# A change to a kernel

A Trainium2 kernel in raw Bass. Each change is traced through the code before it is run; then its result is given, and at the end why.

## The inputs

From the reference program:

~~~python
D_MODEL = 2048
BATCH = 1
SEQ = 256
DEPTH = 1
CHUNK = 64
HEAD_DIM = 64
N_HEADS_SWA = 16
N_KV_SWA = 4
N_HEADS_FOX = 16
WINDOW = 128
WINDOW_CHUNKS = WINDOW // CHUNK
Q_BLOCK = 128
ROPE_THETA = 10000.0
D_FF = 5632
CONV_W = 3
EPS = 1e-5
NEG_INF = -1e30
MIX_WIDTH = (N_HEADS_SWA + N_HEADS_FOX) * HEAD_DIM
SWA_Q = N_HEADS_SWA * HEAD_DIM
SWA_KV = N_KV_SWA * HEAD_DIM
FOX_W = N_HEADS_FOX * HEAD_DIM
IN_SPLITS = (SWA_Q, SWA_KV, SWA_KV, FOX_W, FOX_W, FOX_W, N_HEADS_FOX)
IN_WIDTH = SWA_Q + 2 * SWA_KV + 3 * FOX_W + N_HEADS_FOX
kernel_name = "hymba_swa_sink_fox_convffn"
_drawn_inputs = setup_inputs
def setup_inputs(seed: int = 0) -> dict:
    key = jax.random.key(seed)
    ks = jax.random.split(key, 14)
    f32 = jnp.float32
    x = jax.random.normal(ks[0], (BATCH, SEQ, D_MODEL), f32)
    norm_mix = 1.0 + 0.02 * jax.random.normal(ks[1], (DEPTH, D_MODEL), f32)
    w_in = jax.random.normal(ks[2], (DEPTH, D_MODEL, IN_WIDTH), f32) * D_MODEL ** -0.5
    sinks = 0.5 * jax.random.normal(ks[3], (DEPTH, N_HEADS_SWA), f32)
    b_f = jax.random.uniform(ks[4], (DEPTH, N_HEADS_FOX), f32, 1.0, 5.0)
    w_o = jax.random.normal(ks[5], (DEPTH, MIX_WIDTH, D_MODEL), f32) * MIX_WIDTH ** -0.5
    norm_ffn = 1.0 + 0.02 * jax.random.normal(ks[6], (DEPTH, D_MODEL), f32)
    w_up = jax.random.normal(ks[7], (DEPTH, D_MODEL, 2 * D_FF), f32) * D_MODEL ** -0.5
    conv_w = jax.random.normal(ks[8], (DEPTH, CONV_W, 2 * D_FF), f32) * CONV_W ** -0.5
    conv_b = 0.01 * jax.random.normal(ks[9], (DEPTH, 2 * D_FF), f32)
    w_down = jax.random.normal(ks[10], (DEPTH, D_FF, D_MODEL), f32) * D_FF ** -0.5
    norm_final = 1.0 + 0.02 * jax.random.normal(ks[11], (D_MODEL,), f32)
    return {"x": x, "norm_mix": norm_mix, "w_in": w_in, "sinks": sinks, "b_f": b_f,
            "w_o": w_o, "norm_ffn": norm_ffn, "w_up": w_up, "conv_w": conv_w,
            "conv_b": conv_b, "w_down": w_down, "norm_final": norm_final}
def setup_inputs(seed=0):
    import zlib
    import numpy as np
    out = dict(_drawn_inputs(seed))
    spreads = {}
    factors = {'norm_mix': 5.78, 'sinks': 8.0, 'norm_ffn': 3.85, 'conv_b': 8.0, 'norm_final': 2.909}
    for name, (base, spread) in spreads.items():
        noise = np.random.default_rng([zlib.crc32(name.encode()), seed]).standard_normal(out[name].shape)
        drawn = base * np.exp(spread * noise) if base else spread * noise
        out[name] = __import__('jax').numpy.asarray(drawn.astype(out[name].dtype))
    for name, factor in factors.items():
        out[name] = (out[name] * factor).astype(out[name].dtype)
    return out
~~~

## The kernel

This version passes the check below. Parts that the changes do not touch are left out, as marked.

~~~python
import numpy as np
import concourse.bass as bass
from concourse import mybir
from contextlib import ExitStack
F32 = mybir.dt.float32
R32 = mybir.dt.float32r
ALU = mybir.AluOpType
ACT = mybir.ActivationFunctionType
AX = mybir.AxisListType
P = 128
D = 2048
S = 256
KB = D // P
MT = S // P
HD = 64
# ... lines 16 to 20 left out
QSCALE = HD ** -0.5
# ... lines 22 to 34 left out
GROUPS = D // 512
DOWN_TILES = FB // 2
T_QUAD = 8
QUAD_TILES = 16
VALUE_TILES = tuple(range(12, 16))
T_WO = T_QUAD + QUADS * QUAD_TILES
PAIRS = KB // 2
T_UP = T_WO + GROUPS * PAIRS
UP_TILES = 8
T_DOWN = T_UP + UP_PAIRS * 2 * UP_TILES
OUT_CUTS = (0, 512, 1024, 1536, D)
LAST = RING
SUM_KT = tuple(range(4, 14))
PLAIN_KT = tuple(kt for kt in range(DOWN_TILES) if kt not in SUM_KT)
SUMS_AFTER = ((9, 10, 11, 13, 14, 15, 17, 18, 19, 20), (4, 5, 7, 8, 9, 10, 12, 13, 14, 15))
EXTRA = 2
COMBINE = {0: (0,), 1: (1, 2), 2: (3,), 3: (4,)}
A11, A21, A12, A22 = (0, 0), (0, 1), (1, 0), (1, 1)
S2, S4, S3, S1 = range(4)
def down_plan():
# ... lines 55 to 61 left out
DOWN = down_plan()
DOWN_END = len(DOWN)
T_END = T_DOWN + DOWN_END
# ... lines 65 to 111 left out
class Steps:
    def __init__(self, eng, sem):
        self.eng, self.sem, self.base, self.k, self.i, self.per = eng, sem, 0, 0, 0, 0
# ... lines 115 to 120 left out
    def done(self, ins):
        ins.then_inc(self.sem, 1)
        self.k += 1
    def wait(self):
        self.eng.wait_ge(self.sem, self.i * self.per + (self.base + self.k))
# ... lines 126 to 134 left out
def program(nc, x, norm_mix, w_in, sinks, b_f, w_o, norm_ffn, w_up, conv_w, conv_b, w_down, norm_final,
            ident_c, tri_c, mask_b_c, cos_c, sin_c, out):
    ctx = ExitStack()
    with ctx:
# ... lines 139 to 142 left out
        def sem(name):
            return ctx.enter_context(nc.semaphore(name))
# ... lines 145 to 147 left out
        nat = sb("nat", [P, MT, D])
# ... lines 149 to 210 left out
        gfin = sb("gfin", [P, D])
# ... lines 212 to 223 left out
        z_gain = sb("z_gain", [P, MT, 512])
# ... lines 225 to 227 left out
        pj = ps("pj", [P, 4, 512])
# ... lines 229 to 236 left out
        p5, p6, p7, p8 = tr_ps[:, 1], pj[:, 0], pj[:, 1], pj[:, 3]
        d_w = [sem(f"d_w{i}") for i in range(RING + EXTRA)]
        t_done = [sem(f"t_done{i}") for i in range(2)]
        tsum_s = sem("tsum_s")
        d_x = [sem(f"d_x{i}") for i in range(4)]
        d_id, d_nrm, d_cnv, d_cst, d_tab, d_gf, d_out = (sem(n) for n in (
            "d_id", "d_nrm", "d_cnv", "d_cst", "d_tab", "d_gf", "d_out"))
        hi_done, lo_done, mm_done = sem("hi_done"), sem("lo_done"), sem("mm_done")
        hi_part, lo_part = sem("hi_part"), sem("lo_part")
        act_step, dve_step, pool_step = sem("act_step"), sem("dve_step"), sem("pool_step")
        cst_t, cst_c = sem("cst_t"), sem("cst_c")
        x_t, xhi, xlo = sem("x_t"), sem("xhi"), sem("xlo")
        d_bias = sem("d_bias")
        vf_s, trig_s = sem("vf_s"), sem("trig_s")
        half_s, kq_s, evac_d, evac_a = sem("half_s"), sem("kq_s"), sem("evac_d"), sem("evac_a")
        ones_s = sem("ones_s")
        rms1_root, rms1_done, diag_done, rms1_ps, r1b_done = (sem(n) for n in (
            "rms1_root", "rms1_done", "diag_done", "rms1_ps", "r1b_done"))
        f_abs, f_ln, nlf_s, fcum_ps, fcum_s, nft_ps, nft_s, nft_out, bias_s = (sem(n) for n in (
            "f_abs", "f_ln", "nlf_s", "fcum_ps", "fcum_s", "nft_ps", "nft_s", "nft_out",
            "bias_s"))
        tri_s, kta_s, swap_s, krope_s, nsink_s, quad_s, fq_s = (sem(n) for n in (
            "tri_s", "kta_s", "swap_s", "krope_s", "nsink_s", "quad_s", "fq_s"))
        va_s, never_s, sa_s, sf_s, maxa_s, expa_s, read_s, negmax_s, exp_s, proba_s, prob_s = (sem(n) for n in (
            "va_s", "never_s", "sa_s", "sf_s", "maxa_s", "expa_s", "read_s", "negmax_s", "exp_s", "proba_s", "prob_s"))
        pt_s, d_pa, d_pf, pv_s, mixhi_s, mixlo_s = (sem(n) for n in ("pt_s", "d_pa", "d_pf", "pv_s", "mixhi_s", "mixlo_s"))
        y_s, yturn_s, yhi_s, ylo_s, ysq_s, y2_tot, y2_root, r2_s, r2_out, d_r2 = (sem(n) for n in (
            "y_s", "yturn_s", "yhi_s", "ylo_s", "ysq_s", "y2_tot", "y2_root", "r2_s", "r2_out", "d_r2"))
        d_y = [sem(f"d_y{i}") for i in range(2)]
        pad_s, moved_s, moved_d, u_s, c0_s, conv_s, silu_s, gated_s, ghi_s, glo_s = (sem(n) for n in (
            "pad_s", "moved_s", "moved_d", "u_s", "c0_s", "conv_s", "silu_s", "gated_s", "ghi_s", "glo_s"))
        s_fp, shi_s, slo_s, first_s, comb_s = (sem(n) for n in (
# ... lines 269 to 274 stand in the diff
        r2_dram = nc.dram_tensor("r2_dram", (MT, SIDE, BLOCK), F32).ap()
        win = w_in[0].rearrange("(t c p) n -> t p c n", p=P, c=4)
        wo = w_o[0].rearrange("(t c p) n -> t p c n", p=P, c=2)
        wup = w_up[0].rearrange("(t c p) n -> t p c n", p=P, c=2)
        wdn = w_down[0].rearrange("(t c p) n -> t p c n", p=P, c=2)
        def narrow(t, slot):
            return t[:, slot, 0:TILE].rearrange("p (c n) -> p c n", c=4)
# ... lines 282 to 292 left out
        rows = flat[:, D:D + 5 * P].rearrange("p (j n) -> p j n", j=5)
# ... lines 294 to 305 left out
        ss3 = small[:, 8:16].rearrange("p (m g) -> p m g", m=2)
        part3 = small[:, 16:18]
        root3 = small[:, 18:20]
        r3 = small[:, 20:22]
# ... lines 310 to 320 left out
        def _(sp):
            def load_x(c):
                for m in range(MT):
                    sp.dma_start(nat[:, m, c * 512:(c + 1) * 512],
                                 x[0, m * P:(m + 1) * P, c * 512:(c + 1) * 512]).then_inc(d_x[c], 16)
            def load(t, slot, dst, src):
                sp.wait_ge(lo_done, t - (RING - 1))
                sp.dma_start(dst, src).then_inc(d_w[slot], 16)
            def blocks_out(part, q, landed):
                c0, n = quarters[part]
                sp.wait_ge(pt_s, q * 3 + (part + 1))
                for a in range(SIDE):
                    sp.dma_start(flat[:, c0 + a * n * BLOCK:c0 + (a + 1) * n * BLOCK],
                                 prob_t[a * BLOCK:(a + 1) * BLOCK, c0:c0 + n * P].rearrange("p (b x) -> p b x", b=SIDE)).then_inc(landed, 16)
# ... lines 335 to 344 left out
            for kt in range(4):
                va_slot, ka_slot = 2 * kt % RING, (2 * kt + 1) % RING
                if kt == 0:
                    load_x(0)
                    sp.dma_start(rows[0:KB, 0], norm_mix.rearrange("a (b p) -> (a b) p", p=P)).then_inc(d_nrm, 16)
                if 2 * kt >= RING:
                    sp.wait_ge(lo_done, 2 * kt - (RING - 1))
                sp.dma_start(with_gates(raw, va_slot)[:, :, 0:256], win[kt][:, :, COL_VA:COL_VA + 256]).then_inc(d_w[va_slot], 16)
                sp.dma_start(with_gates(raw, va_slot)[:, :, 256:VA_COLS], win[kt][:, :, COL_F:COL_F + NH]).then_inc(d_w[va_slot], 16)
                if 2 * kt >= RING:
                    sp.wait_ge(lo_done, 2 * kt + 1 - (RING - 1))
                sp.dma_start(narrow(raw, ka_slot), win[kt][:, :, COL_KA:COL_KA + 256]).then_inc(d_w[ka_slot], 16)
                if kt < 3:
                    load_x(kt + 1)
            for dst, src in ((cos_t[:], cos_c), (sin_t[:], sin_c), (tri_f[:], tri_c), (mask_b[:], mask_b_c)):
                sp.dma_start(dst, src).then_inc(d_tab, 16)
            def quad(j, attend):
                for n, col in enumerate((COL_QA, COL_KF, COL_QF, COL_VF)):
                    load_unit(j, n, j * 256 + col, attend)
                    if n == 2:
                        sp.wait_ge(nft_out, 16)
                        sp.wait_ge(fcum_s, 1)
                        sp.wait_ge(trig_s, 2)
                        sp.dma_start(key_bias[:, bass.ds(j * 4, 4), P:384],
                                     nft_dram[bass.ds(j * 4, 4)].partition_broadcast(P)).then_inc(d_bias, 16)
            quad(0, False)
            with sp.Fori(1, QUADS) as j:
                quad(j, True)
            def y_out(s):
                if s in WO_LAST:
                    n = WO_LAST.index(s)
                    sp.wait_ge(yturn_s, n + 1)
                    for a in range(SIDE):
                        c0 = n % 2 * 1024 + a * 256
                        sp.dma_start(flat[:, c0:c0 + 256],
# ... lines 380 to 393 left out
            with sp.Fori(1, UP_PAIRS) as j:
                up_loads(j, False)
            for t, (g, kind, part, kt) in enumerate(DOWN):
                if t < RING:
                    sp.wait_ge(lo_done, T_DOWN + t - (RING - 1))
                elif raw_before(t):
                    sp.wait_ge(lo_done, T_DOWN + raw_before(t)[-1] + 1)
                else:
                    sp.wait_ge(glo_s, UP_PAIRS)
                dst = down_raw(t)[:, 0:TILE]
                if kind == "plain" or part == 0:
                    sp.dma_start(dst.rearrange("p (c n) -> p c n", c=2),
                                 wdn[kt][:, :, (2 * g + part) * 512:(2 * g + part + 1) * 512]).then_inc(d_w[raw_slot(t)], 16)
                elif part == 1:
                    sp.dma_start(dst[:, 512:TILE], wdn[kt][:, 1, (2 * g + 1) * 512:(2 * g + 2) * 512]).then_inc(d_w[raw_slot(t)], 16)
                else:
                    j = sums_index(t - part)
                    sp.wait_ge(tsum_s, j + 1)
                    sp.dma_start(dst, (t13_dram, t42_dram)[part - 2][j]).then_inc(d_w[raw_slot(t)], 16)
            for m in range(MT):
                for k in (1, 0, 2, 3):
                    if k == 0 and m == 1:
                        continue
                    if k == 0:
                        sp.wait_ge(fin_a, 1)
                    else:
                        sp.wait_ge(fin_d, 3 * m + k)
                    cols = slice(OUT_CUTS[k], OUT_CUTS[k + 1])
                    sp.dma_start(out[0, m * P:(m + 1) * P, cols], nat[:, m, cols]).then_inc(d_out, 16)
            sp.wait_ge(d_out, 128)
        @block.gpsimd
        def _(pool):
            pool.memset(ones[:], 1.0).then_inc(ones_s, 1)
            pool.wait_ge(d_x[1], 32)
            for j in range(3):
                pool.dma_start(rows[0:2 * FB, 1 + j], conv_w[0, j].rearrange("(b p) -> b p", p=P)).then_inc(d_cnv, 16)
# ... lines 430 to 437 left out
            def one_at_a_time(turn, step, i):
                if 5 * turn + step > 0:
                    pool.wait_ge(t_done[i], 16 * (5 * turn + step))
                pool.wait_ge(mm_done, turn_tile(turn, 2 * step + i))
# ... lines 442 to 447 left out
            def weight_sums(turn):
# ... lines 449 to 458 left out
                for i in range(2):
# ... lines 460 to 462 left out
                    pool.dma_start(t13_dram[j].rearrange("p (c n) -> p c n", c=2), w[:, :, right],
                                   accum_op=ALU.add).then_inc(t_done[i], 16)
                for i in range(2):
                    j = 2 * turn + i
                    one_at_a_time(turn, 3, i)
                    pool.dma_start(t42_dram[j, :, 512:TILE], t13_dram[j, :, 0:512], accum_op=ALU.add).then_inc(t_done[i], 16)
                for i in range(2):
                    j = 2 * turn + i
                    one_at_a_time(turn, 4, i)
                    pool.dma_start(t42_dram[j, :, 0:512], t42_dram[j, :, 512:TILE], accum_op=ALU.add).then_inc(t_done[i], 16)
# ... lines 473 to 493 left out
            pool.wait_ge(z_s, 8)
            pool.dma_start(gfin[:], norm_final.partition_broadcast(P)).then_inc(d_gf, 16)
        @block.scalar
        def _(act):
            act.dma_start(ident[:], ident_c).then_inc(d_id, 16)
            act.dma_start(rows[KB:2 * KB, 0], norm_ffn.rearrange("a (b p) -> (a b) p", p=P)).then_inc(d_nrm, 16)
            st = Steps(act, act_step)
            def split_hi(t, slot, paired=False):
                act.wait_ge(d_w[slot], (t - slot) * (16 // RING) + (48 if slot % 2 == 0 else 16))
                act.wait_ge(mm_done, t - (RING - 1))
                if paired:
                    ins = act.activation(side_by_side(slot)[:, :, 0], narrow(raw, slot), ACT.Copy)
                else:
                    ins = act.activation(hi[:, slot, 0:TILE], raw[:, slot, 0:TILE], ACT.Copy)
                ins.then_inc(hi_done, 1)
            def split_hi_early(t):
                slot, n = t % RING, SLOT if t % 2 == 0 else TILE
                act.wait_ge(d_w[slot], (t // RING + 1) * (32 if t % 2 == 0 else 16))
                if t >= RING:
                    act.wait_ge(mm_done, t - (RING - 1))
                act.activation(hi[:, slot, 0:n], raw[:, slot, 0:n], ACT.Copy).then_inc(hi_done, 1)
            def split_hi_part(t, c):
                act.wait_ge(d_w[t], 32)
                ins = act.activation(with_gates(hi, t)[:, c], with_gates(raw, t)[:, c], ACT.Copy)
                ins.then_inc(hi_done if c == 3 else hi_part, 1)
            def input_hi(c):
                act.wait_ge(x_t, c // 2 + 1)
                act.activation(act_hi[:, c], x_banks[c][:, 0:S], ACT.Copy, scale=g1[:, c:c + 1]).then_inc(xhi, 1)
            def square(m):
                for c in range(4):
                    act.wait_ge(d_x[c], 32)
                if m > 0:
                    st.wait()
                st.done(act.activation(flat[:, 0:D], nat[:, m, :], ACT.Square, accum_out=ss1[:, m:m + 1]))
            act.wait_ge(cst_t, 1)
            act.activation(cst[:, 0:2 * KB], pj[:, 3, 0:2 * KB], ACT.Copy).then_inc(cst_c, 1)
# ... lines 530 to 557 left out
            def cross_half(pair, dst):
                act.activation(dst[:], pj[:, 2 * pair:2 * pair + 2, S:2 * S], ACT.Copy).then_inc(half_s, 1)
            def values():
                act.activation(vf[:, 0], pj[:, 2, S:2 * S], ACT.Copy, scale=r1c[:, 0:1])
                act.activation(vf[:, 1], pj[:, 3, S:2 * S], ACT.Copy, scale=r1c[:, 1:2]).then_inc(evac_a, 1)
            act.wait_ge(pad_s, 1)
            st.wait()
            act.activation(root1, ss1, ACT.Sqrt, bias=eps, scale=1.0 / D).then_inc(rms1_root, 1)
            split_hi(T_QUAD, 0)
            act.wait_ge(rms1_done, 1)
            act.wait_ge(mm_done, T_QUAD - 1)
# ... lines 569 to 575 left out
            st.wait()
            act.activation(fg[:, 3], fg[:, 2], ACT.Ln, bias=1.0).then_inc(f_ln, 1)
            act.wait_ge(mm_done, T_QUAD)
            cross_half(1, rope_a)
            act.wait_ge(rms1_ps, 1)
            act.activation(r1b[:], sc_ps[:, 0, 0:S], ACT.Copy).then_inc(r1b_done, 1)
            def attention(s, q):
                if s == SOFTMAX:
                    act.wait_ge(maxa_s, q + 1)
                    for i in range(8):
                        act.activation(prob_a[:, i], sc_a[:, i], ACT.Exp, bias=stat_a[:, 0, i:i + 1],
                                       accum_out=stat_a[:, 1, i:i + 1])
                    act.activation(stat_a[:, 3], stat_a[:, 2], ACT.Exp).then_inc(expa_s, 1)
                if s in ACT_EXP:
                    p = ACT_EXP[s]
                    act.wait_ge(negmax_s, q * 2 + (p + 1))
                    for t, (c0, c1) in enumerate(((0, 128), (128, 384))):
                        for h in range(2):
                            pr = prob_f[:, p, h, c0:c1]
                            ins = act.activation(pr, pr, ACT.Exp, bias=stat_f[:, p, 0, 2 * t + h:2 * t + h + 1],
                                                 accum_out=stat_f[:, p, 1, 2 * t + h:2 * t + h + 1])
                    ins.then_inc(exp_s, 1)
                if s == EVACUATE:
                    for n, chunk in enumerate((0, 8)):
                        act.wait_ge(pv_s, q * 2 + (n + 1))
                        act.activation(mix_hi[:, bass.ds(q * 2 + chunk, 2), :].rearrange("p a n -> p (a n)"), tr_ps[:, n],
                                       ACT.Copy).then_inc(mixhi_s, 1)
            def quad(j, attend):
                for s in range(QUAD_TILES):
                    if s in (8, 12):
                        act.wait_ge(mm_done, j * QUAD_TILES + (T_QUAD + s))
# ... lines 607 to 613 left out
                    if s == 4:
                        act.wait_ge(mm_done, j * QUAD_TILES + (T_QUAD + 4))
# ... lines 616 to 625 left out
                    elif s == 2:
                        act.wait_ge(krope_s, 1)
                        for h in range(2):
                            for e in range(2):
                                act.activation(kta[h * 64:h * 64 + 64, e::2, :], qa[e * 64:e * 64 + 64],
                                               ACT.Copy).then_inc(kta_s, 1)
                    elif s == 1:
                        act.wait_ge(nft_ps, 1)
                        act.activation(nft[:].rearrange("p (m b i) -> p m i b", m=MT, b=SIDE),
                                       sc_ps[0:NH, 1, 0:S].rearrange("p (m i b) -> p m i b", m=MT, b=SIDE),
                                       ACT.Copy).then_inc(nft_s, 1)
                        act.wait_ge(fcum_ps, 1)
                        act.activation(fcum[:].rearrange("p a n -> p (a n)"), tr_ps[:, 0, 0:MT * NH], ACT.Copy,
                                       scale=-1.0).then_inc(fcum_s, 1)
                        act.wait_ge(evac_a, 1)
                        act.activation(va[0:64, 1], va[64:128, 0], ACT.Copy).then_inc(va_s, 1)
                        act.activation(va[64:128, 1], va[0:64, 2], ACT.Copy).then_inc(va_s, 1)
                        act.wait_ge(cst_t, 2)
                        act.activation(cst[:, 2 * KB:384], tr_ps[:, 1, 128:480], ACT.Copy).then_inc(cst_c, 1)
# ... lines 645 to 647 left out
                    if s == 15:
                        act.wait_ge(mm_done, j * QUAD_TILES + (T_QUAD + 16))
# ... lines 650 to 653 left out
            def y_squares(n):
                if n > 0:
                    act.wait_ge(ysq_s, MT * n)
                for m in range(MT):
                    act.wait_ge(y_s, 2 * n + m + 1)
                    act.activation(ysq[:, m], nat[:, m, n * 512:(n + 1) * 512], ACT.Square,
                                   accum_out=ss2[:, m, n:n + 1]).then_inc(ysq_s, 1)
            def y_hi_turned(n):
                act.wait_ge(d_y[n % 2], (n // 2 + 1) * PARTS_Y)
                for b in range(4):
                    k = 4 * n + b
                    act.activation(act_hi[:, k].rearrange("p (a x) -> p a x", a=SIDE), y_turned[n % 2][:, b], ACT.Copy, scale=g2[:, k:k + 1]).then_inc(yhi_s, 1)
# ... lines 666 to 672 left out
            def root_of_squares(s):
                if s == 1:
                    act.wait_ge(y2_tot, 1)
                    act.activation(root2, tot2, ACT.Sqrt, bias=eps, scale=1.0 / D).then_inc(y2_root, 1)
# ... lines 677 to 683 left out
            def move_blocks(j, v, first, last, tiles_done):
                act.wait_ge(mm_done, tiles_done)
                if not (isinstance(j, int) and 2 * j + v == 0):
                    act.wait_ge(u_s, step_of(j, v, 2, 0))
                for i in range(first, last):
                    a, b = divmod(i, SIDE)
                    rows = up_banks[v][a * BLOCK:(a + 1) * BLOCK].rearrange("p m (w b i) -> p m w b i", w=4, b=SIDE)[:, :, :, b]
                    ins = act.activation(moved[b * BLOCK:(b + 1) * BLOCK, :, a % 2, a // 2::2].rearrange("p w m i -> p m w i"), rows, ACT.Copy)
                return ins
            def conv_first(j, v, pair):
# ... lines 694 to 696 left out
                for w in range(2 * pair, 2 * pair + 2):
                    act.activation(conv_o[:, v, w], ub[:, w, 2:S + 2], ACT.Identity, scale=tap(2, j * 4 + (w + v * FB)),
# ... lines 699 to 703 left out
            def gated_hi(j):
                act.wait_ge(gated_s, j + 1)
                act.activation(g_hi[:, bass.ds(j * 4, 4), :].rearrange("p a n -> p (a n)"),
                               conv_o[:, 1].rearrange("p w n -> p (w n)"), ACT.Copy).then_inc(ghi_s, 1)
# ... lines 708 to 714 left out
            def up_step(j, v, first):
                for s in range(UP_TILES):
# ... lines 717 to 721 left out
                    elif not first:
# ... lines 723 to 734 left out
            def squares(n):
                if n > 0:
                    act.wait_ge(zsq_s, n)
                for m in range(MT):
                    act.wait_ge(z_s, 2 * n + (m + 5))
                    ins = act.activation(z_gain[:, m], nat[:, m, n * 512:(n + 1) * 512], ACT.Square,
                                         accum_out=ss3[:, m, n:n + 1])
                ins.then_inc(zsq_s, 1)
            def down_hi(t):
                slot = t % RING
                g, kind, part, kt = DOWN[t]
                c0 = 512 if kind == "sums" and part == 1 else 0
                act.wait_ge(d_w[raw_slot(t)], slot_loads(t))
                act.wait_ge(mm_done, T_DOWN + t - (RING - 1))
                act.activation(hi[:, slot, c0:TILE], down_raw(t)[:, c0:TILE], ACT.Copy).then_inc(hi_done, 1)
            def sums_hi(q):
                act.wait_ge(s_fp, 4 * q + 4)
                act.activation(s_hi[:, q], sums[:, 0:384], ACT.Copy)
                act.activation(g_hi[:, 2 * SUM_KT[q], P:2 * P], sums[:, 384:512], ACT.Copy).then_inc(shi_s, 1)
            last_step = (UP_PAIRS - 1, 1)
            half = SIDE * SIDE // 2
            for t in range(DOWN_END):
                if t == 6:
                    act.activation(small[:, 24:25], eps, ACT.Sqrt)
                if t + LEAD < DOWN_END:
# ... lines 760 to 772 left out
                for g in range(2):
                    if t == SUMS_END[g]:
                        act.wait_ge(mm_done, T_DOWN + SUMS_END[g])
                        if g == 0:
                            act.wait_ge(slo_s, len(SUM_KT))
                        act.activation(sums_of[g], p1, ACT.Copy).then_inc(first_s, 1)
                if t == SUMS_END[1]:
                    squares(0)
                if t == SUMS_END[1] + 1:
                    squares(1)
                if t == SUMS_END[1] + 3:
# ... lines 784 to 791 stand in the diff
                act.wait_ge(z_rms, m + 4)
                act.activation(nat[:, m, 0:OUT_CUTS[1]], nat[:, m, 0:OUT_CUTS[1]], ACT.Copy,
                               scale=r3[:, m:m + 1]).then_inc(fin_a, 1)
            act.wait_ge(fin_a, 2)
            act.dma_start(out[0, P:2 * P, 0:OUT_CUTS[1]], nat[:, 1, 0:OUT_CUTS[1]]).then_inc(d_out, 16)
        @block.vector
        def _(dve):
            st = Steps(dve, dve_step)
            def split_lo(t, slot, paired=False):
                dve.wait_ge(hi_done, t + 1)
                if paired:
                    both = side_by_side(slot)
                    dve.tensor_tensor(both[:, :, 1], narrow(raw, slot), both[:, :, 0].bitcast(F32),
                                      ALU.subtract).then_inc(lo_done, 1)
# ... lines 806 to 817 left out
            def input_lo(c):
                dve.wait_ge(xhi, c + 1)
                dve.scalar_tensor_tensor(act_lo[:, c], x_banks[c][:, 0:S], g1[:, c:c + 1],
                                         act_hi[:, c].bitcast(F32), ALU.mult, ALU.subtract).then_inc(xlo, 1)
            dve.memset(small[:, 92:93], 0.0).then_inc(z_s, 4)
# ... lines 823 to 840 left out
            dve.tensor_scalar(nsink[:], nsink[:], -1.0, None, ALU.mult).then_inc(nsink_s, 1)
# ... lines 842 to 849 left out
            for m in range(MT):
                dve.tensor_scalar(diag[:, m], ident[:], r1c[:, m:m + 1], None, ALU.mult).then_inc(diag_done, 1)
            dve.wait_ge(d_tab, 64)
            dve.tensor_copy(tri[:], tri_f[:]).then_inc(tri_s, 1)
            def join_halves(pair, dst, n):
                dve.wait_ge(half_s, n)
                dve.tensor_tensor(dst[:], dst[:], pj[:, 2 * pair:2 * pair + 2, 0:S], ALU.add).then_inc(evac_d, 1)
                dve.wait_ge(evac_d, n)
            def rope(dst, scale):
                st.done(dve.scalar_tensor_tensor(rope_a[:], rope_a[:], scale,
                                                 cos_r[:].unsqueeze(1).broadcast_to([P, 2, S]), ALU.mult, ALU.mult))
                st.done(dve.tensor_tensor(swap[:], swap[:], sin_r[:].unsqueeze(1).broadcast_to([P, 2, S]), ALU.mult))
                st.wait()
                return dve.tensor_tensor(dst[:], rope_a[:], swap[:], ALU.add)
            split_lo(T_QUAD, 0)
            dve.wait_ge(evac_a, 1)
            for m in range(MT):
                st.done(dve.scalar_tensor_tensor(fg[:, 0, m], pj[:, m, 256:VA_COLS], r1c[:, m:m + 1],
                                                 bf_b[:], ALU.mult, ALU.add))
            st.wait()
            dve.scalar_tensor_tensor(fg[:, 1], fg[:, 0], -1.0, fg[:, 0], ALU.mult, ALU.max).then_inc(f_abs, 1)
            st.done(dve.tensor_scalar(fg[:, 4], fg[:, 0], 0.0, None, ALU.min))
# ... lines 872 to 874 left out
            st.wait()
            st.done(dve.tensor_tensor(fg[:, 5], fg[:, 3], fg[:, 4], ALU.subtract))
            st.wait()
# ... lines 878 to 882 left out
            dve.tensor_tensor(cos_r[:], cos_t[:], r1b[:], ALU.mult).then_inc(trig_s, 1)
            dve.tensor_tensor(sin_r[:], sin_t[:], r1b[:], ALU.mult).then_inc(trig_s, 1)
            dve.wait_ge(trig_s, 2)
            def turn_quarters(part):
                c0, n = quarters[part]
                rows = flat[:, c0:c0 + n * P].rearrange("p (k b i) -> p b k i", k=n, b=SIDE)
                cols = prob_t[:, c0:c0 + n * P].rearrange("p (b k i) -> p b k i", k=n, b=SIDE)
                dve.transpose(cols, rows).then_inc(pt_s, 1)
            def attention(s, q):
                if s == SOFTMAX:
# ... lines 893 to 895 left out
                    st.done(dve.tensor_reduce(stat_a[:, 0], sc_a, AX.X, ALU.max, negate=True))
                    st.wait()
                    st.done(dve.tensor_tensor(stat_a[:, 0], stat_a[:, 0], nsv, ALU.min))
                    st.wait()
# ... lines 900 to 916 left out
                if s == DVE_NORM_A:
                    dve.wait_ge(expa_s, q + 1)
                    st.done(dve.tensor_tensor(stat_a[:, 1], stat_a[:, 1], stat_a[:, 3], ALU.add))
                    st.wait()
                    st.done(dve.reciprocal(stat_a[:, 4], stat_a[:, 1]))
                    st.wait()
                    dve.tensor_tensor(prob_a, prob_a, stat_a[:, 4].unsqueeze(2).broadcast_to([P, 8, P]),
                                      ALU.mult).then_inc(proba_s, 1)
# ... lines 925 to 932 left out
                if s in DVE_NORM:
# ... lines 934 to 936 left out
                    st.wait()
# ... lines 938 to 952 left out
            def quad(j, attend):
                for s in range(QUAD_TILES):
                    if s in (8, 12):
                        pair, dst, scale = (1, kf, 1.0) if s == 8 else (0, qf, QSCALE)
                        join_halves(pair, dst, j * 3 + (3 if s == 8 else 4))
                        dve.scalar_tensor_tensor(dst[:], dst[:], scale, r1b[:].unsqueeze(1).broadcast_to([P, 2, S]), ALU.mult,
                                                 ALU.mult).then_inc(kq_s, 1)
# ... lines 960 to 977 left out
                    if s == BIAS:
# ... lines 979 to 982 left out
                        dve.tensor_tensor(kb[:, :, 2 * P:384], kb[:, :, 2 * P:384], mask, ALU.add).then_inc(bias_s, 1)
# ... lines 984 to 1034 left out
            def scale_rows():
                st.wait()
                for pair in range(2):
                    rows = ub[:, 2 * pair:2 * pair + 2, 2:S + 2]
                    dve.tensor_tensor(rows, rows, r2b[:].unsqueeze(1).broadcast_to([P, 2, S]), ALU.mult).then_inc(u_s, 1)
            def conv_rest(j, v, pair):
# ... lines 1041 to 1044 left out
                st.wait()
                for w in range(2 * pair, 2 * pair + 2):
                    dve.scalar_tensor_tensor(conv_o[:, v, w], ub[:, w, 0:S], tap(0, j * 4 + (w + v * FB)),
                                             conv_o[:, v, w], ALU.mult, ALU.add).then_inc(conv_s, 1)
            def gate(j):
                dve.wait_ge(silu_s, j + 1)
                dve.wait_ge(conv_s, j * 8 + 8)
                dve.tensor_tensor(conv_o[:, 1], conv_o[:, 0], conv_o[:, 1], ALU.mult).then_inc(gated_s, 1)
# ... lines 1053 to 1092 left out
            def down_lo(t):
                slot = t % RING
                g, kind, part, kt = DOWN[t]
                c0 = 512 if kind == "sums" and part == 1 else 0
# ... lines 1097 to 1099 left out
            def add_values(q):
# ... lines 1101 to 1105 left out
                dve.tensor_tensor(whole[:], g_hi[:, blocks].rearrange("p b n -> p (b n)").bitcast(F32),
                                  g_lo[:, blocks].rearrange("p b n -> p (b n)").bitcast(F32), ALU.add).then_inc(s_fp, 1)
# ... lines 1108 to 1114 left out
                dve.tensor_tensor(sums[:, 0:P], sums[:, 2 * P:3 * P], whole[:, 3 * P:4 * P], ALU.add).then_inc(s_fp, 1)
# ... lines 1116 to 1122 left out
            def combine(g, step):
                whole, sums = wholes[g], sums_of[g]
                c11, c21, c12, c22 = [nat[:, m, (2 * g + n) * 512:(2 * g + n + 1) * 512] for n in range(2) for m in range(2)]
                if step == 0:
                    dve.wait_ge(mm_done, T_DOWN + SUMS_END[g])
                    dve.tensor_tensor(c11, p2, c11, ALU.add).then_inc(comb_s, 1)
                    dve.tensor_tensor(c21, p4, c21, ALU.add).then_inc(comb_s, 1)
# ... lines 1130 to 1135 left out
                if step == 1:
                    dve.wait_ge(comb_s, 8 * g + 1)
                    dve.tensor_tensor(c11, c11, sums[:], ALU.add).then_inc(z_s, 1)
                    dve.wait_ge(comb_s, 8 * g + 3)
                    dve.wait_ge(z_s, 4 * g + 5)
                    dve.tensor_tensor(sums[:], whole[:], p7, ALU.subtract).then_inc(comb_s, 1)
                if step == 2:
                    dve.tensor_tensor(c12, c12, whole[:], ALU.add).then_inc(comb_s, 1)
                    dve.wait_ge(comb_s, 8 * g + 4)
                    dve.tensor_tensor(c21, c21, sums[:], ALU.subtract).then_inc(z_s, 1)
                if step == 3:
                    dve.wait_ge(comb_s, 8 * g + 4)
                    dve.tensor_tensor(c22, c22, sums[:], ALU.add).then_inc(comb_s, 1)
                    dve.wait_ge(comb_s, 8 * g + 5)
                    dve.tensor_tensor(c12, p5, c12, ALU.add).then_inc(comb_s, 1)
                if step == 4:
                    dve.wait_ge(comb_s, 8 * g + 6)
                    dve.tensor_tensor(c22, p5, c22, ALU.add).then_inc(comb_s, 1)
            def make_z(n, m):
                cols = nat[:, m, n * 512:(n + 1) * 512]
                dve.tensor_tensor(cols, (p3, p8)[m], cols, ALU.add).then_inc(z_s, 1)
            def gain(n):
                dve.wait_ge(zsq_s, n + 1)
                for m in range(MT):
                    ins = dve.tensor_tensor(nat[:, m, n * 512:(n + 1) * 512], nat[:, m, n * 512:(n + 1) * 512],
                                            gfin[:, n * 512:(n + 1) * 512], ALU.mult)
# ... lines 1162 to 1168 left out
            dve.wait_ge(mm_done, T_DOWN)
            for t in range(DOWN_END):
# ... lines 1171 to 1178 left out
                if t + LEAD < DOWN_END:
# ... lines 1180 to 1193 left out
                if t == GROUP_END[0]:
                    dve.wait_ge(mm_done, T_DOWN + GROUP_END[0])
                    dve.wait_ge(comb_s, 8)
                    for m in range(MT):
                        make_z(1, m)
# ... lines 1199 to 1201 left out
                if t == SUMS_END[1] + 5:
                    gain(1)
                if t == SUMS_END[1] + 6:
                    gain(2)
                if t == SUMS_END[1] + 7:
                    dve.tensor_reduce(small[:, 26:28], ss3[:, :, 0:3], AX.X, ALU.add).then_inc(z_tot, 1)
# ... lines 1208 to 1218 stand in the diff
                st.wait()
                for c0, c1 in zip(OUT_CUTS[1:3], OUT_CUTS[2:4]):
                    dve.tensor_scalar(nat[:, m, c0:c1], nat[:, m, c0:c1], r3[:, m:m + 1], None, ALU.mult).then_inc(fin_d, 1)
                dve.wait_ge(zsq_s, 4 + m)
                dve.tensor_scalar(nat[:, m, 3 * 512:D], z_gain[:, m], r3[:, m:m + 1], None, ALU.mult).then_inc(fin_d, 1)
        @block.tensor
        def _(pe):
            pe.wait_ge(ones_s, 1)
            def warm(count):
                for n in range(count):
                    pe.matmul(pj[:, 2, 0:P], ones[:], ones[:], start=True, stop=True)
            warm(WARM)
            pe.wait_ge(d_id, 16)
            def turn_x_pair(pr):
                pe.wait_ge(d_x[pr // 2], 32)
                for c in (2 * pr, 2 * pr + 1):
                    if c >= 4:
                        pe.wait_ge(xlo, c - 3)
                    for m in range(MT):
                        ins = pe.transpose(x_banks[c][:, m * P:(m + 1) * P], nat[:, m, c * P:(c + 1) * P], ident[:])
# ... lines 1239 to 1254 left out
            def features(t, slot, pair, kt, first):
# ... lines 1256 to 1266 left out
                ins.then_inc(mm_done, 1)
            def tokens(t, slot, kt, first, scores_ready):
# ... lines 1269 to 1282 left out
                ins.then_inc(mm_done, 1)
            def values_and_gates(kt):
# ... lines 1285 to 1299 left out
                ins.then_inc(mm_done, 1)
# ... lines 1301 to 1323 left out
            def scores_a():
                for g, chunks, keys in ((0, (0, 3), (0, 128)), (1, (1, 2), (0, 64))):
                    for p in range(2):
                        for c in range(2):
                            for h in range(2):
                                half, c0 = slice(h * HD, (h + 1) * HD), g * 256 + p * P
                                n = 64 if chunks[c] == 0 else P
                                dst = sc_ps[c * 64:c * 64 + 64, h, c0:c0 + P].rearrange("q (b i) -> q i b", b=SIDE)
# ... lines 1332 to 1425 left out
            for s, (n, pair) in enumerate(WO_ORDER):
# ... lines 1427 to 1449 left out
                ins.then_inc(mm_done, 1)
                attention(s + NEXT, QUADS - 1)
            def up_step(j, v, first):
                if not first:
                    pe.wait_ge(moved_s, step_of(j, v, 1, -1))
                elif v == 1:
                    pe.wait_ge(y_s, MT * GROUPS)
                for s in range(UP_TILES):
# ... lines 1458 to 1470 left out
                    ins.then_inc(mm_done, 1)
# ... lines 1472 to 1479 left out
            def down_plain(t):
                g, kind, half, kt = DOWN[t]
                wh, wl = wide(hi, t % RING), wide(lo, t % RING)
                banks = ((p2, p4), (p3, p8))[half]
# ... lines 1484 to 1494 left out
            def down(t, tiles):
                g, kind, half, kt = DOWN[t]
                for c in range(2):
                    for m in tiles:
                        b, cols = 2 * kt + c, slice(m * P, (m + 1) * P)
                        bank = ((p2, p4), (p3, p8))[half][m]
# ... lines 1501 to 1503 left out
            def down_sums(t):
# ... lines 1505 to 1518 left out
                elif part == 1:
                    hi2(p3, *s_part(S4), wh[:, 1], start=q == 0)
                elif part == 2:
# ... lines 1522 to 1530 left out
                elif part == 1:
                    ins = lo1(p3, s_part(S4)[0], wl[:, 1])
                elif part == 2:
# ... lines 1534 to 1539 left out
            for t in range(DOWN_END - LAST):
# ... lines 1541 to 1545 left out
                if DOWN[t][1:3] == ("sums", 0) and kt == SUM_KT[0]:
# ... lines 1547 to 1549 left out
                    else:
                        pe.wait_ge(comb_s, 8)
                        pe.wait_ge(z_s, 8)
                if g == 0 and kind == "sums" and part == 1:
                    pe.wait_ge(slo_s, SUM_KT.index(kt) + 1)
                if kind == "plain":
                    ins = down_plain(t)
                else:
                    ins = down_sums(t)
                ins.then_inc(mm_done, 1)
            for m in range(MT):
# ... lines 1561 to 1566 stand in the diff
    pos = np.arange(S)
    inv = (1.0 / (np.float32(10000.0) ** (np.arange(HD // 2, dtype=np.float32) * np.float32(2.0 / HD)))).astype(np.float32)
    ang = (pos.astype(np.float32)[None, :] * inv[:, None]).astype(np.float32)
    cos, sin = np.cos(ang).astype(np.float32), np.sin(ang).astype(np.float32)
    tri = np.triu(np.ones((P, P), np.float32))
    q, k = np.arange(P)[:, None], np.arange(S)[None, :]
    def mask(valid):
        both = np.concatenate([valid(q, k[:, :P]), valid(q + P, k)], axis=1)
# ... lines 1575 to 1583 left out
def kernel(**inputs):
# ... lines 1585 to 1591 left out
    result = nc.dram_tensor("result", (1, S, D), F32, kind="ExternalOutput").ap()
    program(nc, *args, result)
    return run_bass_kernel_spmd(nc, [arrays], core_ids=[0]).results[0]["result"]
~~~

## The check

Each version is built for the chip and then run in the instruction-level simulator with its race detector on. The run must end, and the outputs must be finite and agree with the reference within bounds. A version can fail by a data race, a semaphore race, a deadlock, NaN or inf, wrong values, a read of memory that it has not written, or a refusal by the build. The simulator fills memory that was never written with NaN and refuses most reads of bytes that still belong to an earlier tile. The race detector takes semaphore waits and drains, with what follows from them, as order. Queue order serves between TensorE's matmuls and transposes, except in the row-tile case below; on another engine it does not order a compute instruction's write after an earlier compute instruction's read, whatever the distance. It also counts as data races, when nothing orders them, two engines on one PSUM bank and 32-partition quadrant, reads included; two matmuls from different row tiles of one tiling mode into one bank and quadrant; and two Pool instructions in which different Q7 cores both read or both write the same 16 partitions, the cores being counted from each operand's start partition. A wait on an engine's compute instruction covers its earlier compute instructions. Most reads of SBUF or PSUM bytes last written under another tensor's name are refused, padding included.

## Change 1, to the kernel above

~~~diff
--- before.py
+++ after.py
@@ -269,6 +269,7 @@
             "s_fp", "shi_s", "slo_s", "first_s", "comb_s"))
         z_s, zsq_s, z_tot, z_root, z_rms, fin_a, fin_d, part_s, last_s = (sem(n) for n in (
             "z_s", "zsq_s", "z_tot", "z_root", "z_rms", "fin_a", "fin_d", "part_s", "last_s"))
+        seeded_s = sem("seeded_s")
         t13_dram = nc.dram_tensor("t13_dram", (TSUMS, P, TILE), F32).ap()
         t42_dram = nc.dram_tensor("t42_dram", (TSUMS, P, TILE), F32).ap()
         nft_dram = nc.dram_tensor("nft_dram", (NH, S), F32).ap()
@@ -784,8 +785,12 @@
                     squares(2)
             act.wait_ge(part_s, 1)
             for m in range(MT):
-                act.wait_ge(z_s, 2 * 3 + m + 5)
-                act.activation(gfin[:, m * 512:(m + 1) * 512], nat[:, m, 3 * 512:D], ACT.Square, accum_out=ss3[:, m, 3:4]).then_inc(zsq_s, 1)
+                if m == 0:
+                    act.wait_ge(z_s, 2 * 3 + 5)
+                else:
+                    act.wait_ge(last_s, 2)
+                z = (nat[:, 0, 3 * 512:D], p8)[m]
+                act.activation(gfin[:, m * 512:(m + 1) * 512], z, ACT.Square, accum_out=ss3[:, m, 3:4]).then_inc(zsq_s, 1)
                 act.wait_ge(zsq_s, 4 + m)
                 act.activation(root3[:, m:m + 1], ss3[:, m, 3:4], ACT.Sqrt, bias=part3[:, m:m + 1],
                                scale=1.0 / D).then_inc(z_root, 1)
@@ -1208,11 +1213,15 @@
                     dve.wait_ge(z_tot, 1)
                     dve.tensor_scalar(part3, small[:, 26:28], 1.0 / D, EPS, ALU.mult, ALU.add).then_inc(part_s, 1)
             dve.wait_ge(comb_s, 16)
+            dve.wait_ge(mm_done, T_END - LAST)
+            dve.tensor_tensor(p8, p8, nat[:, 1, 3 * 512:D], ALU.add).then_inc(seeded_s, 1)
             for m in range(MT):
                 dve.wait_ge(last_s, m + 1)
-                make_z(3, m)
-                dve.wait_ge(z_s, 2 * 3 + m + 5)
-                st.done(dve.tensor_tensor(z_gain[:, m], nat[:, m, 3 * 512:D], gfin[:, 3 * 512:D], ALU.mult))
+                if m == 0:
+                    make_z(3, 0)
+                    dve.wait_ge(z_s, 2 * 3 + 5)
+                z = (nat[:, 0, 3 * 512:D], p8)[m]
+                st.done(dve.tensor_tensor(z_gain[:, m], z, gfin[:, 3 * 512:D], ALU.mult))
                 dve.wait_ge(z_root, m + 1)
                 dve.reciprocal(r3[:, m:m + 1], root3[:, m:m + 1]).then_inc(z_rms, 1)
                 dve.wait_ge(z_rms, m + 4)
@@ -1561,6 +1570,8 @@
                 for t in range(DOWN_END - LAST, DOWN_END):
                     if m == 0:
                         pe.wait_ge(lo_done, T_DOWN + t + 1)
+                    elif t == DOWN_END - LAST:
+                        pe.wait_ge(seeded_s, 1)
                     ins = down(t, [m])
                 ins.then_inc(last_s, 1)
 def constants():
~~~

### Trace

**1. The hunks, in order.**
- Semaphore hunk: adds `seeded_s`.
- ScalarE tail: for m = 0 the wait stays `z_s` ≥ 11. For m = 1 it becomes `last_s` ≥ 2, and the Square reads `p8` instead of `nat[:, 1, 1536:2048]`. It still writes `gfin[:, 512:1024]` and `ss3[:, 1, 3:4]`.
- VectorE tail: adds a wait `mm_done` ≥ `T_END - LAST` and an add of `nat[:, 1, 1536:2048]` into `p8`, which increments `seeded_s`. `make_z(3, 1)` and its `z_s` wait go. `z_gain[:, 1]` is now formed from `p8`.
- TensorE tail: before the first tile of m = 1, a wait `seeded_s` ≥ 1.

**2. Can the new `mm_done` wait be met, and does it cover earlier writes of `p8`?**
The main loop is `for t in range(DOWN_END - LAST)`, with `ins.then_inc(mm_done, 1)` per tile. Since `T_END = T_DOWN + DOWN_END`, the counter ends that loop at T_DOWN + DOWN_END − LAST = `T_END - LAST`. The tail increments only `last_s`, so this is also the maximum, and the wait equals it. It covers every matmul before the tail. The m = 0 tail matmuls follow without `mm_done`, but `down` picks `((p2, p4), (p3, p8))[half][m]`. The seed is right only if the tail tiles have half 1, as the old `make_z(3, m)`, reading `(p3, p8)[m]`, required. So m = 0 tail matmuls go to `p3`.
Are `p3` and `p8` different banks? The line defining `p3` is left out, but in the passing version `make_z(3, 0)` reads `p3` once `last_s` ≥ 1 while TensorE writes `p8` for m = 1. One bank for both would have been counted as a conflict there. The seed add against m = 0 matmuls is therefore clear of a collision.

**3. Does the seed survive the remaining matmuls?**
The Trainium skill on PSUM says VectorE writes neither set nor clear the written bits, and a matmul without `first_mm` adds where the bit is set. `p8` was already being accumulated by earlier half-1 plain tiles, so its bits are set over the columns those matmuls wrote. The start flags inside `down` and `down_plain` are on lines left out; the tail must already be accumulating for the old result to hold, since it spans all K tiles of the group. Sum: earlier partial + `nat` + tail products, which is the old z up to rounding order. Operand rules: the add has one PSUM input (`p8`), one SBUF input, and an fp32 output to PSUM, which is legal on VectorE.

**4. Is the seed's SBUF operand final?**
In `combine` with g = 1, `c22` is m = 1, n = 1: columns (2 + 1)·512 = 1536 to 2048 of `nat[:, 1]`. Its last printed write is step 4, `dve.tensor_tensor(c22, p5, c22, ALU.add).then_inc(comb_s, 1)`. The wait `comb_s` ≥ 16 stands directly before the seed. Printed increments give 2 + 1 + 1 + 2 + 1 = 7 per group, with lines of step 0 left out. The old `make_z(3, 1)` read the same bytes after the same wait of 16, so the operand is complete.

**5. Can the tail deadlock?**
VectorE needs `mm_done` at its maximum, and issues the seed before any `last_s` wait. TensorE's m = 0 pass waits `lo_done` up to `T_END`; those are issued in the VectorE loop over `DOWN_END`, with `LEAD`, ahead of the tail. The hi copies wait at most `mm_done` ≥ T_END − 1 − (RING − 1) = `T_END - RING`, and `LAST = RING`. TensorE's m = 1 pass waits `seeded_s` ≥ 1, which needs the main loop and the combine, but no `last_s`. No cycle.
The `z_s` tally now ends one lower. The printed waits: `squares(2)` needs at most 2·2 + 1 + 5 = 10, `combine` at most 4·1 + 5 = 9, TensorE and Pool need 8, and the tail needs 11. The old wait for 12 is gone on both engines. Closed.

**6. The m = 1 order of `p8` accesses between TensorE and its readers.**
`ins.then_inc(last_s, 1)` sits on the last matmul of each m. TensorE matmuls complete in program order, so `last_s` = 2 means every `p8` write has landed. Both readers wait for 2: VectorE by `dve.wait_ge(last_s, m + 1)`, ScalarE by `act.wait_ge(last_s, 2)`. TensorE writes against either reader are ordered, and the seed write lies before them through `seeded_s`.

**7. Are the two readers of `p8` ordered against each other?**
ScalarE at m = 1: `act.wait_ge(last_s, 2)`, then Square with z = `p8`, all 128 partitions × 512 columns.
VectorE at m = 1: `dve.wait_ge(last_s, 2)`, then `st.done(dve.tensor_tensor(z_gain[:, m], z, gfin[:, 3 * 512:D], ALU.mult))` with z = `p8`, the same bank and all four quadrants.

Is there a path from ScalarE's Square to VectorE's multiply? Square increments `zsq_s` to 5, and the root increments `z_root` to 2. VectorE waits `z_root` ≥ 2 only after the multiply, and `zsq_s` ≥ 5 later still. Before the multiply its ScalarE-related waits are those of m = 0: `z_root` ≥ 1 and `zsq_s` ≥ 4, both met by ScalarE work before the m = 1 Square.

Is there a path from VectorE's multiply to ScalarE's Square? The multiply increments `dve_step` through `st.done`. The printed ScalarE tail waits only `z_rms` ≥ 4 (first reciprocal, m = 0) and then `last_s` ≥ 2 before the Square. `z_rms` ≥ 5 comes after the Square. ScalarE's `st` is on `act_step`, not `dve_step`.

The tail lines of both engines from the m loop on are printed whole, so no hidden wait stands between. The two reads are unordered and start from the same event.

**8. Does a pair of reads count?**
The Trainium skill's PSUM page says any two engines on one bank and quadrant at once raise `PSUM_COLLISION`, ScalarE read with VectorE read included, with wrong data returned. The check also counts reads. Before the change both engines read z from `nat` in SBUF, where two reads are harmless; moving z to `p8` turns this pair into a conflict.

**9. Remaining places.**
`gfin[:, 512:1024]` is written by the m = 1 Square as before; VectorE reads `gfin[:, 1536:2048]`, which is disjoint. `nat[:, 1, 1536:2048]` as output comes from `z_gain[:, 1]`, written after `zsq_s` ≥ 5. The seed's earlier read of those bytes is on VectorE, followed by its own chain of waits: `last_s` ≥ 2 follows `seeded_s` through TensorE. Ordered.

**10. Weighing.**
Seed, accumulation, counts and progress hold. The one fault is step 7: ScalarE and VectorE read bank `p8` with no order between them, both released by `last_s` = 2. It does not depend on values. The forecast is a data race in the form of a PSUM bank conflict.

Verdict before the run: it fails with a data race (chance of passing: 4 in 100).

### Result

The version failed with a data race.

~~~text
PsumBankConflict: PSUM bank conflict (core 0): Activation READ(pj) and the earlier DVE READ(pj) both use PSUM bank 3, partitions 0-31, and nothing orders them: the earlier instruction is DVE instruction #1023 and engine Activation is only synchronized with DVE instructions through #1019.
Prior Instruction I-4168 : DVE TensorTensor wait:S[last_s]>=2 out=[dt.float32@z_gain_104_set+512:[[1024, 128], [1, 512]]] in=[dt.float32@pj_set+1536:[[2048, 128], [1, 512]], dt.float32@gfin_98_set+1536:[[2048, 128], [1, 512]]] op=AluOpType.mult  update:S[dve_step]++1
Current Instruction I-2741 : ACT Activation wait:S[last_s]>=2 out=[dt.float32@gfin_98_set+512:[[2048, 128], [1, 512]], dt.float32@small_57_set+15:[[96, 128], [1, 1]]] in=[dt.float32@pj_set+1536:[[2048, 128], [1, 512]], 0, 1, 0] func=ActivationFunctionType.Square  update:S[zsq_s]++1
~~~

## Trying a fix

Step 7 found this fault: DVE #1023 (I-4168) and the Activation Square (I-2741) both read `pj` bank 3 after `last_s` ≥ 2. Activation is synchronized only through DVE #1019. One read must wait for the other; `zsq_s` = 5 already marks the Square's end.

~~~diff
--- before.py
+++ after.py
@@ -1222,4 +1222,6 @@
                     dve.wait_ge(z_s, 2 * 3 + 5)
                 z = (nat[:, 0, 3 * 512:D], p8)[m]
+                if m == 1:
+                    dve.wait_ge(zsq_s, 5)
                 st.done(dve.tensor_tensor(z_gain[:, m], z, gfin[:, 3 * 512:D], ALU.mult))
                 dve.wait_ge(z_root, m + 1)
~~~

`squares` raises `zsq_s` to 3 and the two tail Squares to 4 and 5, so the new wait puts the multiply after the ScalarE read of `p8`. The m = 1 Square needs only `last_s` ≥ 2 and earlier m = 0 work, so no cycle forms. The remaining risk is the seed: the start flags in `down` are left out, and a wrong sum could have been hidden. The old accumulation makes that unlikely. Chance of passing: 91 in 100.

The patched version passed the check.

The pass confirms that one order between the two reads of `p8` was missing; it says nothing of a chip, where the patched version was not run. The patch cures the fault and keeps the seed add and both `p8` reads. It gives up the overlap of the m = 1 Square with the VectorE multiply. The multiply could instead move below the present `dve.wait_ge(zsq_s, 4 + m)`, with an `st.wait()` after it.

## Why change 1 failed

The rule is printed in the check, and the Trainium skill's PSUM page states it too: two engines on one PSUM bank and quadrant must be ordered, reads included. Before change 1 both engines read z from `nat` in SBUF, and no bank was shared.

A chip could be harmed too: the page measures ScalarE-read with VectorE-read raising `PSUM_COLLISION`, mostly with wrong data. This kernel was not run on one, but one semaphore value releases both 512-column reads.

The trace in hindsight. Step 7 decided it, naming the pair that the message prints.

One claim there is false: ScalarE "waits only `z_rms` ≥ 4 (first reciprocal, m = 0) and then `last_s` ≥ 2". The printed tail also waits `part_s` ≥ 1, `z_s` ≥ 11 and `zsq_s` ≥ 4 before that Square. All three are met before the m = 1 multiply, so the missing order stands. Step 4 also says that the wait `comb_s` ≥ 16 stands directly before the seed; the new `mm_done` wait stands between them, which leaves the order intact.

Step 2 inferred that `p3` and `p8` are different banks, and step 3 leaned on the unprinted start flags inside `down`. Step 4's `comb_s` total rested on left-out lines of `combine`. The patched version keeps the seed add, its waits and its `seeded_s` increment unchanged, which settles those doubts and step 5's for the simulator.

To carry over. When a value read by both ScalarE and VectorE is moved from SBUF to a PSUM bank, look for a semaphore path between the two reads: two waits on the same producer count order each read after the write but not against each other. The rule holds for any two engines on one bank and quadrant, even when they touch different columns.
